# Moving the low-part weight splits of the delta rule's chunk loop from GpSimd to the Vector engine

A Trainium2 kernel in raw Bass, reviewed for correctness before it was run.

## The reference

~~~python
import math, functools
import jax, jax.numpy as jnp
from jax import lax
import numpy as np
D_MODEL = 1024
BATCH = 1
SEQ = 1024
DEPTH = 1
DEC_BATCH = 8
DEC_SEQ = 1
PAST_LEN = 512
PAGE_SIZE = 128
BR_WIDTH = 512
N_BRANCH = 4
DN_HEADS = 4
DN_DK = 128
DN_DV = 128
DN_QKV = 2 * DN_HEADS * DN_DK + DN_HEADS * DN_DV
DN_CHUNK = 64
CONV_W = 4
LRU_WIDTH = 512
LRU_BLOCKS = 8
LRU_BW = LRU_WIDTH // LRU_BLOCKS
LRU_C = 8.0
FOX_HEADS = 4
FOX_HD = 128
Q_BLOCK = 128
FOX_F_BIAS = 3.0
MEM_TOKENS = 256
MEM_HEADS = 4
MEM_HD = 128
EPS = 1e-6
F32 = jnp.float32
IN_SIZES = (
    DN_QKV, DN_HEADS * DN_DV, DN_HEADS, DN_HEADS,
    LRU_WIDTH, LRU_WIDTH,
    FOX_HEADS * FOX_HD, FOX_HEADS * FOX_HD, FOX_HEADS * FOX_HD, FOX_HEADS, FOX_HEADS * FOX_HD,
    MEM_HEADS * MEM_HD, MEM_HEADS * MEM_HD,
    N_BRANCH * D_MODEL)
IN_OFFSETS = tuple(int(o) for o in np.cumsum(IN_SIZES)[:-1])
N_IN = int(sum(IN_SIZES))
FOX_F_OFF = int(sum(IN_SIZES[:9]))
kernel_name = 'hybrid_gdn_rglru_fox_mem_step'
def rms_norm(x, w):
    xf = x.astype(F32)
    y = xf * lax.rsqrt(jnp.mean(xf * xf, axis=-1, keepdims=True) + EPS)
    return (y * w.astype(F32)).astype(x.dtype)
def l2norm(x):
    xf = x.astype(F32)
    return (xf * lax.rsqrt(jnp.sum(xf * xf, axis=-1, keepdims=True) + EPS)).astype(x.dtype)
def causal_conv(x, buf, w):
    k_w = w.shape[0]
    s = x.shape[1]
    xp = jnp.concatenate([buf.astype(x.dtype), x], axis=1)
    y = xp[:, 0:s] * w[0]
    for j in range(1, k_w):
        y = y + xp[:, j:j + s] * w[j]
    return y, xp[:, -(k_w - 1):]
def gated_delta_rule(q, k, v, beta, log_alpha, s0):
    bn, s, h, dk = q.shape
    dv = v.shape[-1]
    c = DN_CHUNK if s % DN_CHUNK == 0 else s
    n = s // c
    def chunks(t):
        t = t.astype(F32).reshape((bn, n, c, h) + t.shape[3:])
        return jnp.moveaxis(t, (1, 3), (0, 2))
    qc, kc, vc = chunks(q), chunks(k), chunks(v)
    bc, gc = chunks(beta), chunks(log_alpha)
    g = jnp.cumsum(gc, axis=-1)
    idx = jnp.arange(c)
    incl = idx[:, None] >= idx[None, :]
    strict = idx[:, None] > idx[None, :]
    decay = jnp.exp(jnp.where(incl, g[..., :, None] - g[..., None, :], -jnp.inf))
    kk = jnp.einsum('nbhid,nbhjd->nbhij', kc, kc)
    lower = jnp.eye(c, dtype=F32) + jnp.where(strict, bc[..., :, None] * decay * kk, 0.0)
    rhs = jnp.concatenate([bc[..., None] * vc, (bc * jnp.exp(g))[..., None] * kc], axis=-1)
    sol = lax.linalg.triangular_solve(lower, rhs, left_side=True, lower=True, unit_diagonal=True)
    u0, w = sol[..., :dv], sol[..., dv:]
    qk = decay * jnp.einsum('nbhid,nbhjd->nbhij', qc, kc)
    kdec = jnp.exp(g[..., -1:] - g)[..., None] * kc
    gend = jnp.exp(g[..., -1])
    def step(st, inp):
        u0_n, w_n, q_n, qk_n, kdec_n, g_n, gend_n = inp
        u = u0_n - jnp.einsum('bhcd,bhvd->bhcv', w_n, st)
        o = (jnp.exp(g_n)[..., None] * jnp.einsum('bhcd,bhvd->bhcv', q_n, st)
             + jnp.einsum('bhij,bhjv->bhiv', qk_n, u))
        st_new = gend_n[..., None, None] * st + jnp.einsum('bhcv,bhcd->bhvd', u, kdec_n)
        return st_new, o
    s_fin, o = lax.scan(step, s0.astype(F32), (u0, w, qc, qk, kdec, g, gend))
    o = jnp.moveaxis(o, (0, 2), (1, 3)).reshape(bn, s, h, dv)
    return o, s_fin
def _affine_combine(left, right):
    a1, b1 = left
    a2, b2 = right
    return a1 * a2, a2 * b1 + b2
def rg_lru(xc, h0, w_r, b_r, w_i, b_i, lam):
    bn, s, wd = xc.shape
    xf = xc.astype(F32)
    xb = xf.reshape(bn, s, LRU_BLOCKS, LRU_BW)
    r = jax.nn.sigmoid(jnp.einsum('bsne,nef->bsnf', xb, w_r.astype(F32)).reshape(bn, s, wd) + b_r)
    i = jax.nn.sigmoid(jnp.einsum('bsne,nef->bsnf', xb, w_i.astype(F32)).reshape(bn, s, wd) + b_i)
    log_a = -LRU_C * r * jax.nn.softplus(-lam.astype(F32))
    a = jnp.exp(log_a)
    bx = jnp.sqrt(-jnp.expm1(2.0 * log_a)) * (i * xf)
    a_cum, b_cum = lax.associative_scan(_affine_combine, (a, bx), axis=1)
    hseq = a_cum * h0.astype(F32)[:, None, :] + b_cum
    return hseq, hseq[:, -1]
def fox_block(q, cq, qpos, k, v, ck, kpos):
    sc = jnp.einsum('bqhd,bkhd->bhqk', q, k, preferred_element_type=F32) * (FOX_HD ** -0.5)
    sc = sc + jnp.swapaxes(cq, 1, 2)[..., :, None] - jnp.swapaxes(ck, 1, 2)[..., None, :]
    sc = jnp.where(kpos[None, :] <= qpos[:, None], sc, -jnp.inf)
    p = jax.nn.softmax(sc, axis=-1)
    return jnp.einsum('bhqk,bkhd->bqhd', p.astype(v.dtype), v)
def fox_sweep(q, cq, qpos, k, v, ck, kpos):
    bn, sq, h, hd = q.shape
    if sq % Q_BLOCK:
        return fox_block(q, cq, qpos, k, v, ck, kpos)
    nb = sq // Q_BLOCK
    qb = jnp.moveaxis(q.reshape(bn, nb, Q_BLOCK, h, hd), 1, 0)
    cqb = jnp.moveaxis(cq.reshape(bn, nb, Q_BLOCK, h), 1, 0)
    qposb = qpos.reshape(nb, Q_BLOCK)
    out = lax.map(lambda blk: fox_block(blk[0], blk[1], blk[2], k, v, ck, kpos), (qb, cqb, qposb))
    return jnp.moveaxis(out, 0, 1).reshape(bn, sq, h, hd)
def fox_prompt(q, k, v, logf):
    s = q.shape[1]
    c = jnp.cumsum(logf.astype(F32), axis=1)
    pos = jnp.arange(s)
    return fox_sweep(q, c, pos, k, v, c, pos)
def fox_sample(q, k, v, logf, cache_k_l, cache_v_l, cache_logf_l, page_table):
    bd, sn = q.shape[:2]
    past = page_table.shape[1] * cache_k_l.shape[1]
    kp = cache_k_l[page_table].reshape(bd, past, FOX_HEADS, FOX_HD).astype(k.dtype)
    vp = cache_v_l[page_table].reshape(bd, past, FOX_HEADS, FOX_HD).astype(v.dtype)
    lp = cache_logf_l[page_table].reshape(bd, past, FOX_HEADS).astype(F32)
    k_all = jnp.concatenate([kp, k], axis=1)
    v_all = jnp.concatenate([vp, v], axis=1)
    c = jnp.cumsum(jnp.concatenate([lp, logf.astype(F32)], axis=1), axis=1)
    kpos = jnp.arange(past + sn)
    qpos = past + jnp.arange(sn)
    return fox_sweep(q, c[:, past:], qpos, k_all, v_all, c, kpos)
def memory_kv(mem, mem_norm_w, w_mem_kv, mem_kn_w):
    bn, m, _ = mem.shape
    mn = rms_norm(mem, mem_norm_w)
    kv = jnp.einsum('bmd,de->bme', mn, w_mem_kv)
    mk, mv = jnp.split(kv, [MEM_HEADS * MEM_HD], axis=-1)
    mk = rms_norm(mk.reshape(bn, m, MEM_HEADS, MEM_HD), mem_kn_w)
    return mk, mv.reshape(bn, m, MEM_HEADS, MEM_HD)
def mem_attend(q, mk, mv):
    sc = jnp.einsum('bqhd,bmhd->bhqm', q, mk, preferred_element_type=F32) * (MEM_HD ** -0.5)
    p = jax.nn.softmax(sc, axis=-1)
    return jnp.einsum('bhqm,bmhd->bqhd', p.astype(mv.dtype), mv)
def hybrid_layer(x, lw, dn_s0, dn_buf0, lru_h0, lru_buf0, mem_k, mem_v, fox_attend):
    bn, s, _ = x.shape
    h = rms_norm(x, lw['norm_w'])
    proj = jnp.einsum('bsd,de->bse', h, lw['w_in']) + lw['b_in']
    (dn_qkv, dn_z, dn_b, dn_a, lru_x, lru_g, fq, fk, fv, ff, fg, mq, mg, mgate) = jnp.split(proj, IN_OFFSETS, axis=-1)
    qkv, dn_buf = causal_conv(dn_qkv, dn_buf0, lw['dn_conv_w'])
    qkv = jax.nn.silu(qkv)
    q, k, v = jnp.split(qkv, [DN_HEADS * DN_DK, 2 * DN_HEADS * DN_DK], axis=-1)
    q = l2norm(q.reshape(bn, s, DN_HEADS, DN_DK)) * (DN_DK ** -0.5)
    k = l2norm(k.reshape(bn, s, DN_HEADS, DN_DK))
    v = v.reshape(bn, s, DN_HEADS, DN_DV)
    beta = jax.nn.sigmoid(dn_b.astype(F32))
    log_alpha = -jnp.exp(lw['dn_A_log'].astype(F32)) * jax.nn.softplus(dn_a.astype(F32) + lw['dn_dt_bias'].astype(F32))
    o, dn_s = gated_delta_rule(q, k, v, beta, log_alpha, dn_s0)
    o = rms_norm(o, lw['dn_onorm_w']) * jax.nn.silu(dn_z.reshape(bn, s, DN_HEADS, DN_DV).astype(F32))
    out_a = o.reshape(bn, s, BR_WIDTH).astype(x.dtype)
    xc, lru_buf = causal_conv(lru_x, lru_buf0, lw['lru_conv_w'])
    hseq, lru_h = rg_lru(xc + lw['lru_conv_b'], lru_h0, lw['lru_w_r'], lw['lru_b_r'],
                         lw['lru_w_i'], lw['lru_b_i'], lw['lru_lambda'])
    out_b = (hseq * jax.nn.silu(lru_g.astype(F32))).astype(x.dtype)
    fq = rms_norm(fq.reshape(bn, s, FOX_HEADS, FOX_HD), lw['fox_qn_w'])
    fk = rms_norm(fk.reshape(bn, s, FOX_HEADS, FOX_HD), lw['fox_kn_w'])
    fv = fv.reshape(bn, s, FOX_HEADS, FOX_HD)
    logf = jax.nn.log_sigmoid(ff.astype(F32))
    o = fox_attend(fq, fk, fv, logf)
    out_c = (o.reshape(bn, s, BR_WIDTH) * jax.nn.silu(fg)).astype(x.dtype)
    mq = rms_norm(mq.reshape(bn, s, MEM_HEADS, MEM_HD), lw['mem_qn_w'])
    o = mem_attend(mq, mem_k, mem_v)
    out_m = (o.reshape(bn, s, BR_WIDTH) * jax.nn.silu(mg)).astype(x.dtype)
    branches = jnp.stack([out_a, out_b, out_c, out_m], axis=2)
    up = jnp.einsum('bsnw,nwd->bsnd', branches, lw['w_branch'])
    gates = jax.nn.sigmoid(mgate.reshape(bn, s, N_BRANCH, D_MODEL))
    merged = jnp.sum(gates * up, axis=2)
    y = x + jnp.einsum('bsd,de->bse', merged, lw['w_out'])
    return y, dn_s, dn_buf, lru_h, lru_buf, fk, fv, logf
def setup_inputs(seed: int = 0) -> dict:
    key = jax.random.key(seed)
    keys = jax.random.split(key, 48)
    kit = iter([keys[i] for i in range(48)])
    def nrm(shape, scale):
        return scale * jax.random.normal(next(kit), shape, F32)
    def gain(shape):
        return 1.0 + nrm(shape, 0.1)
    n_pages = PAST_LEN // PAGE_SIZE
    in_use = DEC_BATCH * n_pages
    n_pool = in_use + (in_use + 3) // 4
    page_table = jax.random.permutation(next(kit), n_pool)[:in_use].reshape(DEC_BATCH, n_pages).astype(jnp.int32)
    x_prompt = nrm((BATCH, SEQ, D_MODEL), 1.0)
    x_sample = nrm((DEC_BATCH, DEC_SEQ, D_MODEL), 1.0)
    mem_prompt = nrm((BATCH, MEM_TOKENS, D_MODEL), 1.0)
    cache_fox_k = nrm((DEPTH, n_pool, PAGE_SIZE, FOX_HEADS, FOX_HD), 1.0)
    cache_fox_v = nrm((DEPTH, n_pool, PAGE_SIZE, FOX_HEADS, FOX_HD), 1.0)
    cache_fox_logf = jax.nn.log_sigmoid(FOX_F_BIAS + nrm((DEPTH, n_pool, PAGE_SIZE, FOX_HEADS), 1.0))
    cache_mem_k = nrm((DEPTH, DEC_BATCH, MEM_TOKENS, MEM_HEADS, MEM_HD), 1.0)
    cache_mem_v = nrm((DEPTH, DEC_BATCH, MEM_TOKENS, MEM_HEADS, MEM_HD), 1.0)
    state_dn = nrm((DEPTH, DEC_BATCH, DN_HEADS, DN_DV, DN_DK), 0.5)
    state_dn_conv = nrm((DEPTH, DEC_BATCH, CONV_W - 1, DN_QKV), 1.0)
    state_lru_h = nrm((DEPTH, DEC_BATCH, LRU_WIDTH), 0.5)
    state_lru_conv = nrm((DEPTH, DEC_BATCH, CONV_W - 1, LRU_WIDTH), 1.0)
    norm_w = gain((DEPTH, D_MODEL))
    w_in = nrm((DEPTH, D_MODEL, N_IN), D_MODEL ** -0.5)
    b_in = nrm((DEPTH, N_IN), 0.02).at[:, FOX_F_OFF:FOX_F_OFF + FOX_HEADS].add(FOX_F_BIAS)
    dn_conv_w = nrm((DEPTH, CONV_W, DN_QKV), 0.5)
    dn_A_log = jnp.log(jax.random.uniform(next(kit), (DEPTH, DN_HEADS), F32, 1.0, 16.0))
    dt = jnp.exp(jax.random.uniform(next(kit), (DEPTH, DN_HEADS), F32, math.log(1e-3), math.log(1e-1)))
    dn_dt_bias = dt + jnp.log(-jnp.expm1(-dt))
    dn_onorm_w = gain((DEPTH, DN_DV))
    lru_conv_w = nrm((DEPTH, CONV_W, LRU_WIDTH), 0.5)
    lru_conv_b = nrm((DEPTH, LRU_WIDTH), 0.02)
    lru_w_r = nrm((DEPTH, LRU_BLOCKS, LRU_BW, LRU_BW), LRU_BW ** -0.5)
    lru_b_r = nrm((DEPTH, LRU_WIDTH), 0.02)
    lru_w_i = nrm((DEPTH, LRU_BLOCKS, LRU_BW, LRU_BW), LRU_BW ** -0.5)
    lru_b_i = nrm((DEPTH, LRU_WIDTH), 0.02)
    a_c = jax.random.uniform(next(kit), (DEPTH, LRU_WIDTH), F32, 0.9, 0.999)
    sig = a_c ** (1.0 / LRU_C)
    lru_lambda = jnp.log(sig) - jnp.log1p(-sig)
    fox_qn_w = gain((DEPTH, FOX_HD))
    fox_kn_w = gain((DEPTH, FOX_HD))
    mem_norm_w = gain((DEPTH, D_MODEL))
    w_mem_kv = nrm((DEPTH, D_MODEL, 2 * MEM_HEADS * MEM_HD), D_MODEL ** -0.5)
    mem_qn_w = gain((DEPTH, MEM_HD))
    mem_kn_w = gain((DEPTH, MEM_HD))
    w_branch = nrm((DEPTH, N_BRANCH, BR_WIDTH, D_MODEL), BR_WIDTH ** -0.5)
    w_out = nrm((DEPTH, D_MODEL, D_MODEL), D_MODEL ** -0.5)
    return {'x_prompt': x_prompt, 'x_sample': x_sample,
            'cache_fox_k': cache_fox_k, 'cache_fox_v': cache_fox_v, 'cache_fox_logf': cache_fox_logf,
            'cache_mem_k': cache_mem_k, 'cache_mem_v': cache_mem_v,
            'state_dn': state_dn, 'state_dn_conv': state_dn_conv,
            'state_lru_h': state_lru_h, 'state_lru_conv': state_lru_conv,
            'page_table': page_table, 'mem_prompt': mem_prompt,
            'norm_w': norm_w, 'w_in': w_in, 'b_in': b_in,
            'dn_conv_w': dn_conv_w, 'dn_A_log': dn_A_log, 'dn_dt_bias': dn_dt_bias, 'dn_onorm_w': dn_onorm_w,
            'lru_conv_w': lru_conv_w, 'lru_conv_b': lru_conv_b, 'lru_w_r': lru_w_r, 'lru_b_r': lru_b_r,
            'lru_w_i': lru_w_i, 'lru_b_i': lru_b_i, 'lru_lambda': lru_lambda,
            'fox_qn_w': fox_qn_w, 'fox_kn_w': fox_kn_w,
            'mem_norm_w': mem_norm_w, 'w_mem_kv': w_mem_kv, 'mem_qn_w': mem_qn_w, 'mem_kn_w': mem_kn_w,
            'w_branch': w_branch, 'w_out': w_out}
def reference(x_prompt, x_sample, cache_fox_k, cache_fox_v, cache_fox_logf, cache_mem_k, cache_mem_v,
              state_dn, state_dn_conv, state_lru_h, state_lru_conv, page_table, mem_prompt,
              norm_w, w_in, b_in, dn_conv_w, dn_A_log, dn_dt_bias, dn_onorm_w,
              lru_conv_w, lru_conv_b, lru_w_r, lru_b_r, lru_w_i, lru_b_i, lru_lambda,
              fox_qn_w, fox_kn_w, mem_norm_w, w_mem_kv, mem_qn_w, mem_kn_w, w_branch, w_out):
    bp = x_prompt.shape[0]
    yp, ys = x_prompt, x_sample
    names = ('fox_k', 'fox_v', 'fox_logf', 'mem_k', 'mem_v', 'dn', 'dn_conv', 'lru_h', 'lru_conv')
    accp = {n: [] for n in names}
    accs = {n: [] for n in names}
    for l in range(DEPTH):
        lw = {'norm_w': norm_w[l], 'w_in': w_in[l], 'b_in': b_in[l],
              'dn_conv_w': dn_conv_w[l], 'dn_A_log': dn_A_log[l], 'dn_dt_bias': dn_dt_bias[l],
              'dn_onorm_w': dn_onorm_w[l], 'lru_conv_w': lru_conv_w[l], 'lru_conv_b': lru_conv_b[l],
              'lru_w_r': lru_w_r[l], 'lru_b_r': lru_b_r[l], 'lru_w_i': lru_w_i[l], 'lru_b_i': lru_b_i[l],
              'lru_lambda': lru_lambda[l], 'fox_qn_w': fox_qn_w[l], 'fox_kn_w': fox_kn_w[l],
              'mem_qn_w': mem_qn_w[l], 'w_branch': w_branch[l], 'w_out': w_out[l]}
        mk, mv = memory_kv(mem_prompt, mem_norm_w[l], w_mem_kv[l], mem_kn_w[l])
        yp, dn_s, dn_b, lh, lb, fk, fv, lf = hybrid_layer(
            yp, lw,
            jnp.zeros((bp, DN_HEADS, DN_DV, DN_DK), F32),
            jnp.zeros((bp, CONV_W - 1, DN_QKV), x_prompt.dtype),
            jnp.zeros((bp, LRU_WIDTH), F32),
            jnp.zeros((bp, CONV_W - 1, LRU_WIDTH), x_prompt.dtype),
            mk, mv, fox_prompt)
        for n, val in zip(names, (fk, fv, lf, mk, mv, dn_s, dn_b, lh, lb)):
            accp[n].append(val)
        fox_fn = functools.partial(fox_sample, cache_k_l=cache_fox_k[l], cache_v_l=cache_fox_v[l],
                                   cache_logf_l=cache_fox_logf[l], page_table=page_table)
        ys, dn_s, dn_b, lh, lb, fk, fv, lf = hybrid_layer(
            ys, lw, state_dn[l], state_dn_conv[l], state_lru_h[l], state_lru_conv[l],
            cache_mem_k[l], cache_mem_v[l], fox_fn)
        for n, val in zip(('fox_k', 'fox_v', 'fox_logf', 'dn', 'dn_conv', 'lru_h', 'lru_conv'),
                          (fk, fv, lf, dn_s, dn_b, lh, lb)):
            accs[n].append(val)
    return (yp, ys,
            jnp.stack(accp['fox_k']), jnp.stack(accp['fox_v']), jnp.stack(accp['fox_logf']),
            jnp.stack(accp['mem_k']), jnp.stack(accp['mem_v']),
            jnp.stack(accp['dn']), jnp.stack(accp['dn_conv']),
            jnp.stack(accp['lru_h']), jnp.stack(accp['lru_conv']),
            jnp.stack(accs['fox_k']), jnp.stack(accs['fox_v']), jnp.stack(accs['fox_logf']),
            jnp.stack(accs['dn']), jnp.stack(accs['dn_conv']),
            jnp.stack(accs['lru_h']), jnp.stack(accs['lru_conv']))
_drawn_inputs = setup_inputs
def setup_inputs(seed=0):
    import zlib
    import numpy as np
    out = dict(_drawn_inputs(seed))
    spreads = {}
    factors = {'cache_fox_logf': 4.012,
     'lru_b_r': 8.0,
     'lru_b_i': 8.0,
     'fox_qn_w': 7.924,
     'mem_qn_w': 8.0}
    for name, (base, spread) in spreads.items():
        noise = np.random.default_rng([zlib.crc32(name.encode()), seed]).standard_normal(out[name].shape)
        drawn = base * np.exp(spread * noise) if base else spread * noise
        out[name] = __import__('jax').numpy.asarray(drawn.astype(out[name].dtype))
    for name, factor in factors.items():
        out[name] = (out[name] * factor).astype(out[name].dtype)
    return out
~~~

## The kernel before

This version passed the check below.

Parts that the change does not touch are left out, as marked.

~~~python
from contextlib import ExitStack, contextmanager
import concourse.bass as bass
from concourse import mybir
F32 = mybir.dt.float32
F32R = mybir.dt.float32r
I32 = mybir.dt.int32
I8 = mybir.dt.int8
ALU = mybir.AluOpType
ACT = mybir.ActivationFunctionType
AX = mybir.AxisListType
P = 128
D = 1024
KD = D // P
SEQ = 1024
NB = 8
TOK = SEQ + NB
G3 = TOK // 3
TT8 = SEQ // P
H = 4
BW = 512
CONV = 4
CH = 128
SB16 = 16
NCH = SEQ // CH
MEM = 256
PAGES = 4
PAGE = 128
PAST = PAGES * PAGE
EPS = 1e-6
LRU_C = 8.0
SCALE = float(P) ** -0.5
NEG = -1e30
RSQRT_SEED = float(0x5F3759DF)
OFF = {}
# ... lines 35 to 40 left out
BROW = {}
# ... lines 42 to 46 left out
NBROW = _r
PROW = {}
# ... lines 49 to 54 left out
NPROW = _r
# ... lines 56 to 89 left out
class Kernel:
    def __init__(self, nc, ins, outs, ctx):
        self.nc, self.i, self.o, self.ctx = nc, ins, outs, ctx
        sb = lambda n, s, d=F32: ctx.enter_context(nc.sbuf_tensor(n, s, d))
        sem = lambda n: ctx.enter_context(nc.semaphore(n))
# ... lines 95 to 107 left out
        self.ps = ctx.enter_context(nc.psum_tensor("ps", [P, 8, 512], F32))
# ... lines 109 to 113 left out
        self.dn_convs = self.dn_space.enter_context(nc.sbuf_tensor("dn_conv_states", [P, 12, 24], F32))
# ... lines 115 to 118 left out
        self.tiles = []
        self.at_load = self.at_hi = self.at_lo = 0
        self.raw_of, self.raw_free = {}, {}
        self.v_sem, self.v_n = sem("vector_step"), [0]
# ... lines 123 to 129 left out
    def sem(self, name):
        s = self.nc.alloc_semaphore(name=name)
# ... lines 132 to 153 left out
    def gate_buffer(self, name):
        at = self.nc.sbuf_base
        with self.nc.sbuf_tensor(name, [P, H, TOK], F32) as G:
# ... lines 157 to 194 left out
    def split_hi(self, act, upto):
        for t in range(self.at_hi, min(upto, len(self.tiles))):
# ... lines 197 to 202 left out
            self.at_hi = t + 1
    def split_lo(self, pool, upto):
        for t in range(self.at_lo, min(upto, len(self.tiles))):
            nk = self.tiles[t][1]
            pool.wait_ge(self.w_hi, t + 1)
            pool.tensor_tensor(self.wL[:, t % 2, 0:nk], self.raw_at(t)[:, 0:nk],
                               self.wH[:, t % 2, 0:nk].bitcast(F32), ALU.subtract).then_inc(self.w_lo, 1)
            self.at_lo = t + 1
    def low_part(self, eng, t):
        nk = self.tiles[t][1]
        eng.wait_ge(self.w_lo, t)
# ... lines 214 to 216 left out
    def lend_lo(self, pool):
        t = self.at_lo
        self.at_lo = t + 1
        pool.wait_ge(self.w_lo, t + 1)
        return t
# ... lines 222 to 271 left out
def setup(K):
    nc, i, block = K.nc, K.i, K.block
    GROUPS = ((0, 1, 2, 3), (4, 5, 6, 7))
    TURNS = [(g, k) for g in range(2) for k in range(KD)]
    BANKS = [1, 2, 4, 5, 6, 7, 1, 2] + 2 * [4, 5, 6, 7]
    held = lambda x: max((y for y in range(x) if BANKS[y] == BANKS[x]), default=None)
    with ExitStack() as c:
        sb = lambda n, s, d=F32: c.enter_context(nc.sbuf_tensor(n, s, d))
        X = sb("x_rows", [P, TT8 + 1, D])
        SQ = sb("x_square", [P, D])
        SS, RS, TM = sb("x_ss", [P, 9]), sb("x_rstd", [P, 9]), sb("x_tm", [P, 9])
        NW, HS = sb("norm_cols", [P, KD]), sb("h_sample", [P, KD, NB])
        BR, PR = sb("bias_rows", [NBROW, P]), sb("par_rows", [NPROW, P])
        ST = sb("state_rows", [24, 1536])
        SL = sb("lru_state_rows", [32, 512])
# ... lines 287 to 313 left out
        HSP = K.ps[:, 1, 0:KD * NB]
# ... lines 315 to 331 left out
        def _(pool):
# ... lines 333 to 336 left out
            pool.memset(K.ones[:], 1.0).then_inc(made, 1)
            K.split_lo(pool, 1)
            pool.wait_ge(rstd, 2)
            pool.tensor_scalar(X[:, 7], X[:, 7], RS[:, 7:8], None, ALU.mult).then_inc(by_pool, 1)
            K.split_lo(pool, 3)
        @block.scalar
        def _(act):
# ... lines 344 to 479 left out
class SmallColumns:
    DNA, FF, DNB = 0, 4, 8
    M = 12
    BANK = 7
    def __init__(self, K, sb):
        M = self.M
# ... lines 486 to 529 left out
    def sync_stores(self, sp):
        K, VT, EX, rows_out = self.K, self.VT, self.EX, self.N["rows_out"]
        DNA, FF, DNB = self.DNA, self.FF, self.DNB
# ... lines 533 to 546 left out
    def act_split(self, act):
        N = self.N
# ... lines 549 to 557 left out
    def act_values(self, act):
        N, DNB = self.N, self.DNB
# ... lines 560 to 564 left out
    def act_turned(self, act):
        N = self.N
# ... lines 567 to 599 left out
    def pe_logits(self, pe):
        K, N = self.K, self.N
# ... lines 602 to 608 left out
    def pe_turn(self, pe):
        K, N, M = self.K, self.N, self.M
# ... lines 611 to 614 left out
    def pe_sums(self, pe):
        N, VT, FF = self.N, self.VT, self.FF
# ... lines 617 to 619 left out
    def pe_rows(self, pe):
        K, N = self.K, self.N
# ... lines 622 to 659 left out
def conv_tiles(K, t0, n, name, states, par, silu, OUT, tag, tail, masks=None, squares=0, sums=None, small=False, side=None,
               first_tiles=None):
    nc = K.nc
    PAD = CONV - 1
# ... lines 664 to 668 left out
    with ExitStack() as c:
        sb = lambda n_, s, d=F32: c.enter_context(nc.sbuf_tensor(tag + n_, s, d))
        XI = sb("_in", [P, 2, PAD + TOK])
        TH = sb("_th", [P, 2, TOK]) if silu else None
# ... lines 673 to 676 left out
        small = SmallColumns(K, lambda n_, s, d=F32: c.enter_context(nc.sbuf_tensor(n_, s, d))) if small else None
        if True:
# ... lines 679 to 689 left out
            def _(pool):
# ... lines 691 to 696 left out
                if masks:
                    for x in range(15):
                        K.split_lo(pool, min(t0 + 3 + x, t0 + n))
                        masks.part(pool, x)
                K.split_lo(pool, end_lo)
            @block.scalar
            def _(act):
# ... lines 704 to 808 left out
class ConvTail:
    BANK = 7
# ... lines 811 to 815 left out
    def pe(self, pe, r):
        K = self.K
# ... lines 818 to 828 left out
    def sync(self, sp):
        K = self.K
# ... lines 831 to 833 left out
CONV_OF = {"dn_conv_w": "dn_qkv", "lru_conv_w": "lru_x"}
# ... lines 835 to 851 left out
def gate_branch(K, t0, name, G, tag, side=None, spill=None, fetch=None, fresh=False,
# ... lines 853 to 856 left out
    with ExitStack() as c:
        sb = lambda n_, s, d=F32: c.enter_context(nc.sbuf_tensor(tag + n_, s, d))
        TH = sb("_gth", [P, TOK])
        th, silu = K.sem(tag + "_gth"), K.sem(tag + "_silu")
        out = [K.sem(f"{tag}_g_out{q}") for q in range(2)] if spill is not None else None
        if True:
# ... lines 863 to 892 left out
            def _(pool):
                K.split_lo(pool, t0 + 4 + 1)
            @block.scalar
            def _(act):
# ... lines 897 to 923 left out
            def _(dve):
# ... lines 925 to 927 left out
                for j in range(4):
                    if side:
                        side.dve_part(dve, j)
                    if j == 3 and next_by_dve:
                        dve.wait_ge(K.w_lo, K.at_lo)
                        K.split_lo(dve, t0 + 4 + 2)
                    dve.wait_ge(th, j + 1)
                    g = G[:, slot(j)]
# ... lines 936 to 956 left out
class BranchIn:
    FIRST, COUNT = 0, H
# ... lines 959 to 976 left out
class BranchByHead(BranchIn):
    FIRST, COUNT = H - 1, H + 1
# ... lines 979 to 982 left out
class Merge:
    NT = 3
# ... lines 985 to 1001 left out
    def sync(self, sp, each=None):
        K = self.K
# ... lines 1004 to 1019 left out
    def pool(self, pool, upto):
        self.K.split_lo(pool, upto)
    def act(self, act, upto, each=None):
        K, t0 = self.K, self.t0
# ... lines 1024 to 1042 left out
    def dve(self, dve, each=None):
        K, NT, TH = self.K, self.NT, self.TH
# ... lines 1045 to 1073 left out
    def pe(self, pe):
        K = self.K
# ... lines 1076 to 1082 left out
def merge_branch(K, t0, n, br, here, **how):
    nc = K.nc
    with ExitStack() as c:
        m = Merge(K, lambda n_, s: c.enter_context(nc.sbuf_tensor(n_, s, F32)), t0, n, br, here, **how)
# ... lines 1087 to 1116 left out
def merge_and_output(K, t0, br, here):
    nc, i = K.nc, K.i
    HALF = D // 2
    NX = 6
# ... lines 1121 to 1124 left out
    with ExitStack() as c:
        sb = lambda n_, s, d=F32: c.enter_context(nc.sbuf_tensor(n_, s, d))
        m = Merge(K, sb, t0, 3, br, here)
        half = lambda x: x.rearrange("p j t -> p (j t)")[:, 0:KD * HALF].rearrange("p (k c) -> p k c", k=KD)
        WH = [sb("o_wH", [P, KD, HALF], F32R)[:], half(br.L[:])]
        at = nc.sbuf_base
        WL = [sb("o_wL", [P, KD, HALF], F32R)[:], half(br.H[:])]
        RAW = [nc.alloc_sbuf_tensor_at("o_w_raw", [P, KD, HALF], F32, offset=at)[:], half(br.G[:])]
# ... lines 1133 to 1135 left out
        ROWS = sb("o_decode_rows", [P, KD, 32 + NB], F32R)
        X = m.TH[:].rearrange("p s t -> p (s t)")[:, 0:NX * HALF].rearrange("p (s c) -> p s c", s=NX)
# ... lines 1138 to 1302 left out
class UnitFactors(Side):
    N_SUMS = 2 * H * TT8
    def __init__(self, K, kept, c, sums):
# ... lines 1306 to 1311 left out
        tmp = lambda n_, s: c.enter_context(nc.sbuf_tensor("u" + n_, s, F32))
# ... lines 1313 to 1316 left out
    def sync_part(self, sp, j):
        K, N = self.K, self.N
# ... lines 1319 to 1332 left out
    def dve_first(self, dve):
        K, N = self.K, self.N
# ... lines 1335 to 1345 left out
    def dve_part(self, dve, j):
        if j != 1:
            return
        K, N, R, DS, DR, DM = self.K, self.N, self.R, self.DS, self.DR, self.DM
# ... lines 1350 to 1359 left out
    def pe_part(self, pe, j, k):
        K, N = self.K, self.N
# ... lines 1362 to 1371 left out
    def act_before(self, act, j):
        K, N = self.K, self.N
# ... lines 1374 to 1390 left out
class UnitsAndMemory(UnitFactors):
    def __init__(self, K, kept, c, tail, t_kv, sums):
        super().__init__(K, kept, c, sums)
        self.tail = tail
        tmp = lambda n_, s: c.enter_context(K.nc.sbuf_tensor("y" + n_, s, F32))
        self.GZ = tmp("_z_slots", [P, 2, TOK])
        self.X = tmp("_x", [P, 2, D])
        self.MH, self.ML = (c.enter_context(K.nc.sbuf_tensor(x, [P, KD, MEM], F32R)) for x in ("memH", "memL"))
# ... lines 1399 to 1411 left out
    def act_before(self, act, j):
        super().act_before(act, j)
        Y = self.Y
# ... lines 1415 to 1433 left out
    def dve_part(self, dve, j):
        super().dve_part(dve, j)
        K, Y = self.K, self.Y
        SS, RS, TM = self.M
# ... lines 1438 to 1466 left out
def delta_rule(K, masks, units, out, t0, t_kv):
    nc = K.nc
    LV = 3
    SLOTS = 16
    NS = P // SB16
    LO, UP, NEGM, STR = masks.LO, masks.UP, masks.NEGM, masks.STR
    with ExitStack() as c:
        sb = lambda n_, s, d=F32: c.enter_context(nc.sbuf_tensor("d" + n_, s, d))
# ... lines 1475 to 1477 left out
        QG, VB, KD_ = sb("_qgT", [P, 3, H, P]), two("_vb"), one("_kdec")
        NU, QKT = out.NU, out.QKT
        SQ = M1
        NB_ = sb("_blocks", [P, SB16, H, SB16])
        CUT = out.CUT
        YC, YT, I16 = sb("_y_block", [P, H, SB16]), sb("_y_term", [P, H, SB16]), sb("_eye_block", [P, SB16])
        ST, DT, W = (one(n_) for n_ in ("_state", "_dT", "_w"))
        RN, GC = units.RN, units.GC
        GATE, KN, spilled = out.GATE, out.KN, out.spilled
        SC, GE, GL = sb("_sc", [P, 3, NCH, H]), sb("_ge", [P, NCH, H]), sb("_g_end", [P, NCH, H])
        OS, OR, OM = sb("_os", [P, H]), sb("_or", [P, H]), sb("_om", [P, H])
# ... lines 1489 to 1491 left out
        S = {n_: K.sem("dn_" + n_) for n_ in
# ... lines 1493 to 1495 left out
        B = [K.ps[:, b].rearrange("p (h d) -> p h d", h=H) for b in range(8)]
        BM, BX, BY = B[3], B[4], B[5]
# ... lines 1498 to 1500 left out
        mb = lambda ap: ap.unsqueeze(1).broadcast_to([P, H, P])
        tile_of = lambda ch, s: t0 + 1 + 2 * ch + s // 8
        END = t0 + 2 * NCH + 2
        RUN_IN = 3
        turn_at = lambda ch: 4 if ch < RUN_IN else 1
        product_at = lambda ch: {5: 1, 7: 2, 9: 3} if ch < RUN_IN else {3: 1, 6: 2, 9: 3}
        rows_at = lambda ch: (11, 6, 6)[ch] if ch < RUN_IN else 5
        exp_at = lambda ch: (15, 11, 9)[ch] if ch < RUN_IN else 7
        early, block = K.left, K.block
        def gram_products(pe, ch):
# ... lines 1511 to 1549 left out
        if True:
            @block.sync
            def _(sp):
# ... lines 1553 to 1578 left out
                for ch in range(NCH):
                    spill(tile_of(ch, 0) - 1)
                    K.loads(sp, tile_of(ch, 0) + 3)
                    if ch < 2:
                        rows(ch + 2)
                    if ch + 1 < NCH:
                        store_blocks(ch + 1)
                        load_blocks(ch + 1)
                    spill(tile_of(ch, 0))
                    K.loads(sp, tile_of(ch, 8) + 3)
                    if 1 <= ch < NCH - 3:
                        rows(ch + 3)
                spill(END - 2)
                K.loads(sp, END + 2)
                sp.wait_ge(S["fine"], 1)
                K.store(sp, K.o["dn_state"][0, 0].rearrange("h v k -> v h k"), KN[:])
                spill(END - 1)
                out.n = [len(range(t0 + q, END, 2)) for q in range(2)]
            @block.gpsimd
            def _(pool):
# ... lines 1599 to 1613 left out
                    g.do(pool.tensor_tensor(GC[:, 0], GC[:, 0], GC[:, 1], ALU.mult))
                def decayed_queries(ch):
                    if ch >= 3:
                        pool.wait_ge(S["o"], ch - 2)
                    pool.tensor_tensor(QG[:, ch % 3], qT(ch), GC[:, 0], ALU.mult).then_inc(S["qg"], 1)
                def prepare_rows(ch):
                    pool.wait_ge(S["kn"], ch + 1)
                    pool.wait_ge(S["sc"], 3)
                    if ch:
                        pool.wait_ge(S["ds"], ch)
                    pool.tensor_tensor(KD_[:], KN[:], bc(SC[:, 1, ch]), ALU.mult).then_inc(S["kb"], 1)
                def solve(ch):
                    pool.wait_ge(S["block_in"], 16 * (ch + 1))
                    g.do(pool.tensor_copy(YC[:], I16[:].unsqueeze(1).broadcast_to([P, H, SB16])))
                    for m in range(SB16 - 1):
                        n = SB16 - 1 - m
                        term = pool.tensor_tensor(YT[:, :, 0:n], NB_[:, m, :, m + 1:SB16],
                                                 YC[:, :, m:m + 1].broadcast_to([P, H, n]), ALU.mult)
                        if m == SB16 - 2:
                            term.then_inc(S["solved"], 1)
                            pool.wait_ge(S["solved"], ch + 1)
                        else:
                            g.do(term)
                        g.do(pool.tensor_tensor(YC[:, :, m + 1:SB16], YC[:, :, m + 1:SB16], YT[:, :, 0:n], ALU.add))
                def spread(ch):
                    if ch:
                        pool.wait_ge(S["u"], ch)
                    part = lambda x: x.rearrange("p (b i) -> p b i", i=SB16)
                    pool.tensor_tensor(Y[:].rearrange("p h (b i) -> p h b i", i=SB16),
                                      YC[:].unsqueeze(2).broadcast_to([P, H, NS, SB16]),
                                      part(masks.BLK[:]).unsqueeze(1).broadcast_to([P, H, NS, SB16]), ALU.mult
                                      ).then_inc(S["upy"], 1)
                early(pool)
                pool.memset(ST[:], 0.0).then_inc(S["zero"], 1)
                decay(0)
                decayed_products(0)
                pool.wait_ge(K.w_lo, t0)
                K.split_lo(pool, t0 + 2)
                before(pool)
                decayed_queries(0)
                pool.wait_ge(S["zero"], 2)
                solve(0)
                spread(0)
                decay(1)
                prepare_rows(0)
                decayed_products(1)
                decayed_queries(1)
                for ch in range(NCH):
                    if ch < RUN_IN:
                        K.split_lo(pool, tile_of(ch, 0) + 2)
                    if ch + 2 < NCH:
                        decay(ch + 2)
                    if ch >= RUN_IN:
                        K.split_lo(pool, tile_of(ch, 0) + 2)
                    if ch + 1 < NCH:
                        solve(ch + 1)
                    if ch < 2:
                        spread(ch + 1)
                    if ch + 2 < NCH:
                        decayed_products(ch + 2)
                        decayed_queries(ch + 2)
                    K.split_lo(pool, tile_of(ch, 8) + 2)
                    if 2 <= ch < NCH - 1:
                        spread(ch + 1)
                    if ch + 1 < NCH:
                        prepare_rows(ch + 1)
                K.split_lo(pool, END + 1)
            @block.scalar
            def _(act):
                a = K.A(act)
                def gate(t):
                    g = t - t0
                    act.wait_ge(K.tile_done, t + 1)
                    if g >= 2:
                        act.wait_ge(spilled[g % 2], 16 * (g // 2))
                    K.evac_by_bank(act, t, GATE[:, g % 2])
                def prepare_gram(ch):
                    act.wait_ge(S["diff"], ch + 1)
                    act.activation(DT[:], DT[:], ACT.Exp).then_inc(S["decay"], 1)
                    act.activation(GC[:, 0], GC[:, 0], ACT.Exp).then_inc(S["unit"], 1)
                def prepare_rows(ch):
                    act.wait_ge(S["tok"], ch + 1)
                    if ch >= 1:
                        act.wait_ge(S["kb"], ch)
                    act.activation(KN[:], B[6], ACT.Identity).then_inc(S["kn"], 1)
                def level(ch, l):
                    act.wait_ge(S["m1"], ch * LV + l)
                    act.activation(M1[:], BM, ACT.Identity).then_inc(S["m1e"], 1)
                def output(ch):
                    act.wait_ge(S["oT"], ch + 1)
                    act.activation(qT(ch), B[7], ACT.Identity,
                                   scale=K.par[:, PROW["dn_onorm_w"]:PROW["dn_onorm_w"] + 1]).then_inc(S["oTe"], 1)
                K.split_hi(act, t0 + 2)
                before(act)
                act.wait_ge(S["gl"], 1)
                act.activation(GL[:].rearrange("p c h -> p (c h)"), K.ps[:, 7, 0:NCH * H], ACT.Identity
                               ).then_inc(S["gld"], 1)
                act.wait_ge(S["gld"], 1)
                act.activation(GE[:], GL[:], ACT.Exp).then_inc(S["gld"], 1)
                a.step(act.activation(SC[:, 2], K.TK[:, :, 0], ACT.Exp))
                act.wait_ge(S["sc"], 1)
                act.activation(SC[:, 1], SC[:, 1], ACT.Exp).then_inc(S["gld"], 1)
                prepare_rows(0)
                for ch in range(NCH):
                    for s in range(SLOTS):
                        if s in (0, 8):
                            gate(tile_of(ch, s) - 1)
                        if s in product_at(ch):
                            level(ch, product_at(ch)[s])
                        if s in (2, 10):
                            K.split_hi(act, tile_of(ch, s) + 2)
                        if s == rows_at(ch) and ch + 1 < NCH:
                            prepare_rows(ch + 1)
                        if s == 6 and ch == 0:
                            prepare_gram(1)
# ... lines 1729 to 1737 left out
                        if s == exp_at(ch) and ch + 2 < NCH:
                            prepare_gram(ch + 2)
                gate(END - 2)
                K.split_hi(act, END + 1)
                output(NCH - 1)
                act.wait_ge(S["fin"], 1)
                act.activation(KN[:], BY, ACT.Identity).then_inc(S["fine"], 1)
                gate(END - 1)
            @block.vector
            def _(dve):
# ... lines 1748 to 1762 left out
                    dve.tensor_copy(Y[:], BY).then_inc(S["upy"], 1)
                def rest(ch):
                    dve.wait_ge(S["ks"], ch + 1)
                    dve.tensor_tensor(KS[:], BX, bc(SC[:, 0, ch]), ALU.mult).then_inc(S["rest"], 1)
                    dve.wait_ge(S["rest"], 2 * ch + 1)
                    dve.wait_ge(S["vb"], ch + 1)
                    dve.tensor_tensor(VB[:, ch % 2], VB[:, ch % 2], KS[:], ALU.subtract).then_inc(S["rest"], 1)
                def square_sums(ch):
                    dve.wait_ge(S["ocp"], ch + 1)
                    v.do(dve.tensor_reduce(OS[:], SQ[:], AX.X, ALU.add))
                def norm(ch):
                    v.do(dve.tensor_scalar(OS[:], OS[:], 1.0 / P, EPS, ALU.mult, ALU.add))
                    rsqrt(v, OS[:], OR[:], OM[:])
                    dve.tensor_tensor(O[:], O[:], bc(OR[:]), ALU.mult).then_inc(S["on"], 1)
                def decayed(ch):
                    if ch:
                        dve.wait_ge(S["state"], ch)
                    dve.tensor_tensor(STG[:], ST[:], bc(GE[:, ch]), ALU.mult).then_inc(S["stg"], 1)
                def state(ch):
                    dve.wait_ge(S["stg"], ch + 1)
                    dve.wait_ge(S["ds"], ch + 1)
                    dve.tensor_tensor(ST[:], STG[:], BY, ALU.add).then_inc(S["state"], 1)
                before(dve)
                dve.tensor_reduce(I16[:], K.ident[:].rearrange("p (b i) -> p i b", i=SB16), AX.X, ALU.add
                                  ).then_inc(S["zero"], 1)
                dve.wait_ge(S["gld"], 2)
                dve.tensor_tensor(SC[:, 1], GL[:], K.TK[:, :, 0], ALU.subtract).then_inc(S["sc"], 1)
                dve.wait_ge(S["gld"], 3)
                v.do(dve.tensor_tensor(SC[:, 0], SC[:, 2], K.TK[:, :, 2], ALU.mult))
                rk_all = RN[:, 1].rearrange("p h t -> p t h")
                dve.tensor_tensor(SC[:, 0], SC[:, 0], rk_all, ALU.mult).then_inc(S["sc"], 1)
                dve.tensor_tensor(SC[:, 1], SC[:, 1], rk_all, ALU.mult).then_inc(S["sc"], 1)
                dve.wait_ge(S["sc"], 3)
                dve.wait_ge(S["zero"], 2)
                prepare_rows(0)
                for ch in range(NCH):
                    if ch:
                        square_sums(ch - 1)
                    if 1 <= ch < NCH - 1:
                        gram_values(dve, v, ch + 1)
                    if ch == 2:
                        cut_blocks(dve, v, ch + 1)
                    first_x(ch)
                    if 1 <= ch < NCH - 1 and ch != 2:
                        cut_blocks(dve, v, ch + 1)
                    if ch:
                        norm(ch - 1)
                    level(ch, 1)
                    if 1 <= ch < NCH - 1:
                        prepare_rows(ch + 1)
                    turned_x(ch, 2)
                    level(ch, 2)
                    if ch == 0:
                        gram_values(dve, v, 1)
                    decayed(ch)
                    turned_x(ch, 3)
                    if ch == 0:
                        cut_blocks(dve, v, 1)
                    level(ch, 3)
                    rest(ch)
                    if ch == 0:
                        prepare_rows(1)
                    state(ch)
                square_sums(NCH - 1)
                norm(NCH - 1)
            @block.tensor
            def _(pe):
                def bulk(t, k):
                    K.project_step(pe, t, K.hH, K.hL, k)
                def gram(ch):
                    if ch >= 2:
                        pe.wait_ge(S["ocp"], ch - 1)
                    if ch >= 3:
                        pe.wait_ge(S["oTe"], ch - 2)
                    if ch:
                        pe.wait_ge(S["kn"], ch)
                        pe.wait_ge(S["vb"], ch)
                    gram_products(pe, ch)
                def rows(ch):
                    pe.wait_ge(S["nu"], ch + 1)
                    pe.wait_ge(S["cut"], ch + 1)
                    if ch == 0:
                        pe.wait_ge(S["gld"], 1)
                    for h in range(H):
                        pe.transpose(B[6][:, h], kT(ch, h), K.ident[:])
                    for h in range(H):
                        last = pe.transpose(B[7][:, h], vT(ch, h), K.ident[:])
                    last.then_inc(S["tok"], 1)
                def turn(ch):
                    pe.wait_ge(S["upy"], ch * (LV + 1) + 1)
                    if ch:
                        pe.wait_ge(S["m1e"], ch * LV)
                    for h in range(H):
                        last = pe.transpose(BM[:, h], Y[:, h], K.ident[:])
                    last.then_inc(S["turned"], 1)
                def product(ch, l):
                    pe.wait_ge(S["upx"], ch * LV + l)
                    for h in range(H):
                        last = pe.matmul(BM[:, h], NU[:, ch % 2, h], X[:, h], start=True, stop=True)
                    last.then_inc(S["m1"], 1)
                    if l == 1:
                        return
                    pe.wait_ge(S["upy"], ch * (LV + 1) + l - 1)
                    for h in range(H):
                        last = pe.transpose(BY[:, h], X[:, h], K.ident[:])
                    last.then_inc(S["yT"], 1)
                def update(ch, l):
                    pe.wait_ge(S["m1e"], ch * LV + l)
                    pe.wait_ge(S["upy"], ch * (LV + 1) + l)
# ... lines 1872 to 1923 left out
                for ch in range(NCH):
                    for s in range(SLOTS):
# ... lines 1926 to 1941 left out
                        if s == 14:
                            added(ch)
                        bulk(tile_of(ch, s), s % 8)
                for k in range(8):
                    bulk(END - 1, k)
                    if k == 3:
                        pe.wait_ge(S["state"], NCH)
# ... lines 1949 to 1954 left out
        def left(eng):
            eng.wait_ge(*K.emptied(END - 1))
            eng.wait_ge(S["on"], NCH)
            eng.wait_ge(S["fine"], 1)
        K.left = left
        out.state_stored = state_stored
class DeltaDecode(Side):
    POOL_AT = ((0,), (1, 2), (3, 4, 5), (6, 7))
    def __init__(self, K, kept, c):
        nc = K.nc
        self.K = K
        sb = lambda n_, s, d=F32: kept.enter_context(nc.sbuf_tensor("e" + n_, s, d))
        big = lambda n_, s: c.enter_context(nc.sbuf_tensor("e" + n_, s, F32))
# ... lines 1968 to 1995 left out
    def pool_part(self, pool, j):
        K, N, SD, ADD, UU = self.K, self.N, self.SD, self.ADD, self.UU
# ... lines 1998 to 2009 left out
    def dve_part(self, dve, x):
        K, N, SK, UU, T, SD = self.K, self.N, self.SK, self.UU, self.T, self.SD
# ... lines 2012 to 2033 left out
    def late_pe(self, pe, j, k):
        K, N = self.K, self.N
# ... lines 2036 to 2042 left out
    def late_act(self, act, j):
        K, N = self.K, self.N
# ... lines 2045 to 2052 left out
    def late_dve(self, dve):
        K, N = self.K, self.N
# ... lines 2055 to 2061 left out
class Lru(Side):
    def __init__(self, K, c, tail, kept):
# ... lines 2064 to 2066 left out
        sb = lambda n_, s, d=F32: c.enter_context(nc.sbuf_tensor("l" + n_, s, d))
# ... lines 2068 to 2076 left out
    def conv_sync(self, sp):
        K = self.K
# ... lines 2079 to 2090 left out
    def late_sync(self, sp):
        K = self.K
# ... lines 2093 to 2095 left out
    def pe_part(self, pe, j, k):
        K, N = self.K, self.N
# ... lines 2098 to 2112 left out
    def late_pe(self, pe):
        K, N = self.K, self.N
# ... lines 2115 to 2121 left out
    def act_before(self, act, j):
        K, N = self.K, self.N
# ... lines 2124 to 2136 left out
    def act_after(self, act, j):
        N = self.N
# ... lines 2139 to 2144 left out
    def late_act(self, act):
        K, N = self.K, self.N
# ... lines 2147 to 2156 left out
    def dve_part(self, dve, j):
        K, N, A, U = self.K, self.N, self.A, self.U
# ... lines 2159 to 2178 left out
class RowTurns:
    BANK = 6
# ... lines 2181 to 2193 left out
    def pe(self, pe, turn):
        K = self.K
# ... lines 2196 to 2206 left out
    def act(self, act, turn):
        K = self.K
# ... lines 2209 to 2215 left out
def project_tiles(K, t0, n, row, DST, tag, x=None, cols=TOK, turns=None, rows=None, stores=(), RQ=None,
# ... lines 2217 to 2225 left out
    with ExitStack() as c:
        sb = lambda n_, s, d=F32: c.enter_context(nc.sbuf_tensor(tag + n_, s, d))
        if RQ is not None:
            QS, QM = sb("_qss", [P, H, TT8]), sb("_qtm", [P, H, TT8])
            norms = SquareSums(K, sb, tag, lambda j: DST[:, j], QS[:].rearrange("p h t -> p (h t)"), 7)
        if rows is not None:
            row_list, sizes, norm, after = rows
            nt = len(sizes)
            T = sb("_t", [P, H, P])
            SS, RN, TM = (sb(x_, [P, nt, H]) for x_ in ("_ss", "_rn", "_tm"))
        flat = lambda x_: x_[:].rearrange("p a h -> p (a h)")
        if True:
# ... lines 2238 to 2263 left out
            def _(pool):
                if side:
                    for j in range(n):
                        if j < n - 1:
                            K.split_lo(pool, t0 + j + 2)
                        if j == 0:
                            before(pool)
                        side.pool_part(pool, j)
                    side.lent = K.lend_lo(pool)
                if not by_dve:
                    K.split_lo(pool, end + 1 if preload else end)
                if ahead:
                    K.split_lo(pool, end + 2)
            @block.scalar
            def _(act):
# ... lines 2279 to 2332 left out
            def _(dve):
                v = K.V(dve)
                if by_dve:
                    dve.wait_ge(K.w_lo, K.at_lo)
                    K.split_lo(dve, end)
                if side or rows is not None or RQ is not None:
                    before(dve)
                if side:
                    for j in range(n):
                        if j == n - 1:
                            K.low_part(dve, side.lent)
                        side.dve_part(dve, j)
                if rows is not None:
# ... lines 2346 to 2428 left out
def attend(K, KT, V, RQ, Q, tag, fox, t0, nt, new_bulk, turned, branch=None):
# ... lines 2430 to 2432 left out
    NL = 3
    LEAD = 6
    UB = 4 if fox else MEM // P
# ... lines 2436 to 2439 left out
    W = SEQ if fox else MEM
    NP = PAGES if fox else MEM // P
    PW = NP * P
    R = NB * H
    END = t0 + nt
    PARTS = 2 * len(its)
# ... lines 2446 to 2450 left out
    if fox:
        KEYS, LOGF, MAX, EXP, TURN, LAST = (3, 4, 5, 6, 7, 11, 12, 13), 14, 15, 16, 17, 31
        VALUES = (19, 20, 21, 22, 23, 27, 28, 29)
    else:
        KEYS, LOGF, MAX, EXP, TURN, LAST = (4, 6, 8, 10, 12, 14, 16, 18), 19, 19, 20, 21, 31
        VALUES = (22, 23, 24, 25, 26, 27, 28, 29)
# ... lines 2457 to 2459 left out
    with ExitStack() as c:
        sb = lambda n_, s, d=F32: c.enter_context(nc.sbuf_tensor(tag + n_, s, d))
        bulk = new_bulk(sb)
        LG = sb("_logits", [P, NL, W])
        PT = sb("_pT", [P, 2, UB, P])
        OQ = sb("_o_rows", [P, 2, P])
        NM, RS = sb("_negmax", [P, 4]), sb("_sum", [P, 4])
        if fox:
            C, PG, c_in, pg_in, drained = fox
        N = {x: K.sem(tag + "_" + x) for x in ("rel", "s", "lg", "max", "exp", "rs", "pT",
                                               "pTe", "v", "od", "b", "oe")}
        KV = sb("_kv", [P, 2, NP, H, P])
        QB = sb("_qb", [P, H * P])
        QS, QN, QM = sb("_qs", [NB, H]), sb("_qn", [NB, H]), sb("_qm", [NB, H])
        SB = sb("_scores", [P, NP, NB, H])
        DLG = sb("_d_logits", [P, H * P])
        ROWS2 = [QB, DLG]
        SUMS = [heads(x[:]) for x in ROWS2]
        QR = DLG[0:NB, 0:H * P].rearrange("p (h d) -> p h d", h=H)
        DL = DLG[0:R, 0:PW]
        PC = sb("_p_cols", [P, NP, R])
        DM, DS = sb("_dm", [R, 1]), sb("_ds", [R, 1])
        OA = sb("_oa", [P, R])
        M = {x: K.sem(tag + "_d_" + x) for x in
             ("q", "qsq", "qr", "q_out", "qb0", "qb1", "k_in0", "k_in1", "used", "sc", "scT", "max", "exp", "p", "pT", "vs",
              "pTe", "v_in0", "v_in1", "o", "oa", "lf_in", "lfT", "lfs", "row_in", "newT", "newv")}
        if fox:
            LF = sb("_lf", [P, NP, NB, H])
            CC = QB[0:R]
            LN, SN = sb("_lf_new", [R, 1]), sb("_s_new", [R, 4])
# ... lines 2490 to 2493 left out
        BANK = K.ps[:, 7]
        TB = 5
        VO, BO = K.ps[:, 6, 0:P], K.ps[:, 6, P:2 * P]
        decode_out = lambda: Q(slice(None), slice(SEQ, TOK)).rearrange("p h b -> p b h")
        before, block, last_norms = K.left, K.block, K.last_norms
        if True:
            @block.sync
            def _(sp):
# ... lines 2502 to 2549 left out
                for n in range(len(its)):
# ... lines 2551 to 2561 left out
                    for t in ended_at[2 * n] + ended_at[2 * n + 1]:
                        bulk.sync(sp, t)
                K.loads(sp, END + 2)
            @block.gpsimd
            def _(pool):
# ... lines 2567 to 2569 left out
                for n, (h, t) in enumerate(its):
                    if n == NL:
                        K.split_lo(pool, t0 + 2)
                        before(pool)
                    if fox:
# ... lines 2575 to 2582 left out
                    if n >= 2:
                        for x in begun_at[n - 2]:
                            K.split_lo(pool, x + 2)
                K.split_lo(pool, END + 1)
            @block.tensor
            def _(pe):
# ... lines 2589 to 2820 left out
            def _(act):
# ... lines 2822 to 2868 left out
                for n in range(len(its)):
# ... lines 2870 to 2885 left out
                    for t in begun_at[n]:
                        K.split_hi(act, t + 2)
                K.split_hi(act, END + 1)
                divide(len(its) - 1)
                out(len(its) - 2)
# ... lines 2891 to 2898 left out
def build(nc, ins, outs):
    with ExitStack() as ctx:
        K = Kernel(nc, ins, outs, ctx)
        dram = lambda name, shape: nc.dram_tensor(name, shape, F32).ap()
# ... lines 2903 to 2957 left out
        in_stack = lambda c: (lambda n_, s, d=F32: c.enter_context(nc.sbuf_tensor(n_, s, d)))
        KX = K.merged[:, H:2 * H]
        fox, kept, values, ends, memory = (ExitStack() for _ in range(5))
        with K.joined():
            setup(K)
            with ExitStack() as c:
# ... lines 2964 to 2967 left out
                with ExitStack() as c2:
# ... lines 2969 to 2973 left out
                    KV = units.KV
# ... lines 2975 to 2978 left out
            VR = fox.enter_context(nc.sbuf_tensor("fox_v_rows", [P, TT8, H, P], F32))
            RQ = fox.enter_context(nc.sbuf_tensor("fox_rq", [P, H, TT8], F32))
            C = fox.enter_context(nc.sbuf_tensor("fox_c_bc", [P, SEQ], F32))
            PG = fox.enter_context(nc.sbuf_tensor("fox_pages", [1, NB * PAGES], I32))
# ... lines 2983 to 2985 left out
            VX = values.enter_context(nc.sbuf_tensor("fox_vT", [P, H, TOK], F32))
            VS = values.enter_context(nc.sbuf_tensor("fox_v_new_rows", [NB, H, P], F32))
            with nc.sbuf_tensor("fox_k_new_rows", [NB, H, P], F32) as KS:
                KR = K.merged[:, 0:H].rearrange("p h t -> p (h t)")[:, 0:SEQ * H].rearrange(
# ... lines 2990 to 3002 left out
        with K.joined():
# ... lines 3004 to 3019 left out
            with K.gate_buffer("z_gate") as GA:
                z_in = K.sem("z_in")
                in_a = BranchIn(K, "m0", GA, K.OT, K.OT_r, loaded=z_in)
                with K.gate_buffer("c_gate") as G:
                    in_c = BranchIn(K, "m2", G, K.merged, None)
                    gate_branch(K, at["fg"], "fg", G[0], "gc", fetch=(GA[0], K.d_z, z_in), then=in_c)
                    with nc.sbuf_tensor("c_low", [P, H, TOK], F32R) as LO:
# ... lines 3027 to 3029 left out
            G = ends.enter_context(K.gate_buffer("b_m_gate"))
            h_kept = [ends.enter_context(nc.sbuf_tensor(n_, s, F32))
                      for n_, s in (("lru_h_cols", [P, H, 9]), ("lru_h_rows", [9, BW]))]
            with ExitStack() as c:
# ... lines 3034 to 3037 left out
                lru.A2 = c.enter_context(nc.sbuf_tensor("l_a_squared", [P, TOK], F32))
                gate_branch(K, at["lru_g"], "lru_g", G[0], "gb", lru, fresh=True)
            KV = memory.enter_context(nc.sbuf_tensor("mem_kv_in", [P, 2 * H, MEM], F32))
# ... lines 3041 to 3043 left out
        with K.joined():
            sb = in_stack(memory)
            KX, VX = KV[:, 0:H], KV[:, H:2 * H]
            KR, VR = sb("mem_k_rows", [P, 2, H, P]), sb("mem_v_rows", [P, 2, H, P])
            RQ = sb("mem_rq", [P, H, TT8])
# ... lines 3049 to 3066 left out
INS = ["x_prompt", "x_sample", "cache_fox_k", "cache_fox_v", "cache_fox_logf", "cache_mem_k", "cache_mem_v",
# ... lines 3068 to 3071 left out
OUTS = [("y", (1, SEQ, D)), ("y_s", (NB, 1, D)),
# ... lines 3073 to 3078 left out
def kernel(**inputs):
# ... lines 3080 to 3084 left out
    for name in INS:
        a = np.ascontiguousarray(inputs[name])
        arrays["in_" + name] = a
        ins[name] = nc.dram_tensor("in_" + name, a.shape, mybir.dt.from_np(a.dtype), kind="ExternalInput").ap()
    for name, shape in OUTS:
        outs[name] = nc.dram_tensor("out_" + name, shape, F32, kind="ExternalOutput").ap()
# ... lines 3091 to 3094 left out
~~~

## The change

Inside `delta_rule`, each streamed weight tile is split into a high part by the Scalar engine and a low part (raw minus high). The low parts of the loop's tiles were computed on GpSimd between its decay, solve and spread steps. The change computes them on the Vector engine with `K.low_part`, twice per chunk, so GpSimd can keep to the delta-rule chain. GpSimd's tile counter is then moved to `END`, and it still makes the tile that the next phase needs first.

~~~diff
--- before.py
+++ after.py
@@ -1658,26 +1658,22 @@
                 prepare_rows(0)
                 decayed_products(1)
                 decayed_queries(1)
                 for ch in range(NCH):
-                    if ch < RUN_IN:
-                        K.split_lo(pool, tile_of(ch, 0) + 2)
                     if ch + 2 < NCH:
                         decay(ch + 2)
-                    if ch >= RUN_IN:
-                        K.split_lo(pool, tile_of(ch, 0) + 2)
                     if ch + 1 < NCH:
                         solve(ch + 1)
                     if ch < 2:
                         spread(ch + 1)
                     if ch + 2 < NCH:
                         decayed_products(ch + 2)
                         decayed_queries(ch + 2)
-                    K.split_lo(pool, tile_of(ch, 8) + 2)
                     if 2 <= ch < NCH - 1:
                         spread(ch + 1)
                     if ch + 1 < NCH:
                         prepare_rows(ch + 1)
+                K.at_lo = END
                 K.split_lo(pool, END + 1)
             @block.scalar
             def _(act):
                 a = K.A(act)
@@ -1807,8 +1803,9 @@
                         cut_blocks(dve, v, ch + 1)
                     if ch:
                         norm(ch - 1)
                     level(ch, 1)
+                    K.low_part(dve, tile_of(ch, 0) + 1)
                     if 1 <= ch < NCH - 1:
                         prepare_rows(ch + 1)
                     turned_x(ch, 2)
                     level(ch, 2)
@@ -1819,8 +1816,9 @@
                     if ch == 0:
                         cut_blocks(dve, v, 1)
                     level(ch, 3)
                     rest(ch)
+                    K.low_part(dve, tile_of(ch, 8) + 1)
                     if ch == 0:
                         prepare_rows(1)
                     state(ch)
                 square_sums(NCH - 1)
~~~

## The check

The check is the build for the chip, then a run in the instruction-level simulator with its race detector on. The run must end, and the outputs must be finite and agree with the reference within bounds. The ways it can end:

A. it passes
B. a data race: two accesses to the same memory (SBUF, PSUM or DRAM) that nothing orders, a PSUM bank conflict among them
C. a semaphore race: a wait that different increments can meet, or an increment or clear that is not ordered with a wait and can change what the wait sees
D. deadlock or hang: instructions wait on each other for ever, whether the build finds the cycle, the simulator stops, or the run times out
E. NaN or inf turns up in an output or on the way
F. wrong values: finite, but they differ from the reference by more than the check allows
G. a read of memory that was never written or still holds another tile's data, or an access out of bounds
H. the build refuses the kernel: no space, an operand or instruction that the hardware rules do not allow, or a check of the builder such as low-precision accumulation
I. the chip stops the program with an error

## The review, before the run

**Coverage of tiles.** `tile_of(ch, s) = t0 + 1 + 2*ch + s//8`, `NCH` is 8 and `END = t0 + 18`.
- Before the loop GpSimd finishes through tile t0+1 (`K.split_lo(pool, t0 + 2)`).
- The Vector engine makes t0+2ch+2 and t0+2ch+3 for ch = 0..7, which is t0+2 to t0+17.
- `K.at_lo = END` followed by `K.split_lo(pool, END + 1)` makes t0+18.
- Every tile is made once and the total of `w_lo` is unchanged.

**GpSimd to Vector handover.** `low_part` opens with `eng.wait_ge(self.w_lo, t)`. The first Vector tile therefore waits for t0+2, after both GpSimd increments. Safe.

**Slot reuse in `wL[:, t % 2]`.** The low part needs `w_hi` at t+1. The high split of tile t must itself follow the matmuls of tile t-2. This is the same dependence that `split_lo` relied on. Safe, though the body of `split_hi` is not shown.

**Deadlock.**
- The first low part of a chunk follows Vector `level(ch, 1)`. That depends on ACT's level 1 at slot 3 or 5, after ACT's split at slot 2. PE needs the result at slot 8, and level 1 already had to precede PE's level-2 product at slot 6 or 7.
- The second follows `rest(ch)`, which depends on ACT's level 3 at slot 9. ACT's split at slot 10 has no need of later Vector work. PE needs this tile at slot 0 of the next chunk.
- No cycle was found.

**GpSimd's lost waits on `w_hi`.** The visible GpSimd steps carry their own waits: `S["o"]`, `S["kn"]`, `S["ds"]`, `S["block_in"]`, `S["u"]`. The start of `decay` is not shown, so a small risk of a data race remains.

**Dtypes and numerics.** The subtraction and operands are unchanged, and `K.low_part(dve, side.lent)` is already used elsewhere. Safe.

**Vector back to GpSimd at `END`: the least trusted place.** Tile END-1 = t0+17 is made by the Vector engine after `rest(7)`, and its increment should take `w_lo` from END-1 to END. Tile END is made by GpSimd, whose increment should take it to END+1. `split_lo` waits only on `pool.wait_ge(self.w_hi, t + 1)`, here END+1, and not on `w_lo`.

Tracing that wait back:
- ACT does `gate(END - 2)` and then `K.split_hi(act, END + 1)`.
- `gate(END - 2)` needs tile END-2 finished, which is PE's bulk step at ch 7, slot 15.
- Tile END-2 needs `w_lo` at END-1 only. That excludes the Vector engine's last low part.
- PE's late work in chunk 7 depends on `rest(7)`, but the low part comes after `rest(7)` in Vector order.
- The next Vector signal is `S["state"]`. PE waits for `S["state"], NCH` only after step k = 3 of tile END-1.
- GpSimd's earlier steps end with `prepare_rows(7)`, which waits on `S["ds"]` at 7, from chunk 6.
- The raw-buffer load of tile END would give the order only with a single raw slot. A load lead of two tiles makes that unlikely.

So the two increments are unordered. PE's wait for `w_lo >= END` before tile END-1 can be met by GpSimd's increment for tile END while the low part of END-1 is still unwritten. Any later wait that frees the raw slot of END-1 would share the ambiguity.

In likely timing the Vector engine wins, because GpSimd first needs the slot-15 matmuls, an evacuation and a high split. Values should then be right, but nothing enforces the order.

The other handovers do enforce it. `lend_lo` has `pool.wait_ge(self.w_lo, t + 1)`, `gate_branch` has `dve.wait_ge(K.w_lo, K.at_lo)`, and this same function has `pool.wait_ge(K.w_lo, t0)`. The new handover lacks `pool.wait_ge(K.w_lo, END)`. A detector that follows orderings rather than times should report a semaphore race on `w_lo`.

Chances: A 0.18, B 0.06, C 0.68, D 0.04, E 0.01, F 0.01, G 0.01, H 0.01, I 0.00.
Forecast: C.

## The result

The version failed with a semaphore race.

~~~text
SemaphoreRace: Pool (I-3843) increments semaphore 105:w_lo from 42 to 43 and is not ordered after PE (I-6794)'s wait for it >= 42, which can be met by DVE (I-4651) (incremented it to 42) and also by this update: on hardware the wait may pass after either.
~~~

## The repair

A later version passed the same check. Against the failing version:

~~~diff
--- before.py
+++ after.py
@@ -1667,18 +1667,19 @@
                         spread(ch + 1)
                     if ch + 2 < NCH:
                         decayed_products(ch + 2)
                         decayed_queries(ch + 2)
                     if 2 <= ch < NCH - 1:
                         spread(ch + 1)
                     if ch + 1 < NCH:
                         prepare_rows(ch + 1)
                 K.at_lo = END
+                pool.wait_ge(K.w_lo, K.at_lo)
                 K.split_lo(pool, END + 1)
             @block.scalar
             def _(act):
                 a = K.A(act)
                 def gate(t):
                     g = t - t0
                     act.wait_ge(K.tile_done, t + 1)
                     if g >= 2:
                         act.wait_ge(spilled[g % 2], 16 * (g // 2))
~~~

## Why

**The lines.** Three lines together cause the fault. `K.low_part(dve, tile_of(ch, 8) + 1)` gives the last loop tile to the Vector engine. `K.at_lo = END` moves a build-time Python counter past the Vector tiles and emits no instruction. `K.split_lo(pool, END + 1)` then makes tile END on GpSimd. Its printed body waits on `pool.wait_ge(self.w_hi, t + 1)` and never on `w_lo`, although it increments `w_lo`.

**The arithmetic.** At ch = 7, `tile_of(7, 8) + 1` is t0+17, which is END-1. The Vector engine's increment there should take `w_lo` from END-1 to END, and GpSimd's increment for tile END takes it from END to END+1. From the chunk loop on, that is the only place in this function where a GpSimd increment follows a Vector one. The message has DVE bringing `w_lo` to 42 and Pool going from 42 to 43, so END is 42 and t0 is 24. The value of t0 is inferred from this; its assignment is not printed. A PE wait for 42 fits tile 41, that is END-1.

**Why nothing orders them.** GpSimd's wait leads to ACT's `K.split_hi(act, END + 1)`, which follows `gate(END - 2)`. That gate waits on `K.tile_done` for tile END-2, which PE completes at ch 7, slot 15. No printed wait on this path asks for the Vector low part of END-1, which stands after `rest(7)` in Vector order. If GpSimd's increment came while that low part was pending, `w_lo` would reach 42 without it, and PE's wait would pass. Before the change GpSimd made both tiles in program order, so the value 42 had one meaning.

In the failing run DVE did arrive first: the message says it "incremented it to 42". The report is about an order that the program does not enforce.

**The repair.** Its one added line is `pool.wait_ge(K.w_lo, K.at_lo)`, with `K.at_lo` equal to END. GpSimd cannot make its increment until the Vector increment has arrived, so `w_lo >= 42` again implies that the low part of END-1 is finished. This cures the fault: the false meeting of the wait becomes impossible. The line comes after all of GpSimd's chunk work, and the repaired version passed, so it closes no cycle.

**Not involved.** The opposite handover, GpSimd to Vector at tile t0+2, is ordered, because `low_part` opens with `eng.wait_ge(self.w_lo, t)`. The first added call, `K.low_part(dve, tile_of(ch, 0) + 1)`, needed no change. `K.at_lo = END` stays as it was.

**Not settled.** The rest of `low_part` and the PE wait itself are not printed. No run shows GpSimd arriving first, nor what the outputs would then be.

## On a chip

It could do harm on a chip: by the Trainium skill's "Trainium Architecture — The Big Picture", engines run in parallel and synchronise only through semaphores, so if GpSimd incremented first, PE could read `wL` for tile END-1 before it was written and produce silently wrong sums. The simulated run had the Vector engine first, and GpSimd has a long chain to wait for, so the window may be narrow. This rests on the code, the page and the message's own words about hardware; not run on a chip.

## The review in hindsight

The review was right, in both the letter and the place. The deciding step was to take the handover at `END` separately from the one at t0+2 and to ask what GpSimd's increment waits for: "`split_lo` waits only on `pool.wait_ge(self.w_hi, t + 1)`, here END+1, and not on `w_lo`." It then followed that wait back through ACT and PE to tile END-2 and found that the last Vector low part was not on the path.

It also compared the place with handovers elsewhere that carry a `w_lo` wait, and named the missing `pool.wait_ge(K.w_lo, END)`, which is the repair.

One link was closed by likelihood only: a raw-slot wait might have given the order, and it was called "unlikely" from the load lead, since those lines are not printed. The tool message settles that link.

## What to carry to other kernels

When work that increments a counting semaphore moves to a second engine, check every change of incrementing engine, in both directions. A wait for value n means "the n-th piece is done" only if no increment for a later piece can come before the n-th. Here `low_part` opened with a wait on `w_lo` and `split_lo` did not, and a Python counter such as `K.at_lo` orders nothing at run time. One wait by the incoming engine on the value already due restored the order and the version passed.
